# A change to a kernel

A Trainium2 kernel in raw Bass. Each change is traced through the code before it is run; then its result is given, and at the end why.

## The inputs

From the reference program:

~~~python
D_MODEL = 1024
BATCH = 1
SEQ = 512
DEPTH = 1
CTX_LEN = 256
GRID_W = 64
D_MIX = D_MODEL
RW_WIDTH = D_MIX // 2
RW_HEAD = 64
RW_HEADS = RW_WIDTH // RW_HEAD
DECAY_LORA = 64
AAA_LORA = 64
MLA_WIDTH = D_MIX - RW_WIDTH
MLA_HEADS = 8
QK_NOPE = 64
QK_ROPE = 32
QK_DIM = QK_NOPE + QK_ROPE
V_HEAD = MLA_WIDTH // MLA_HEADS
Q_LORA = 384
KV_LORA = 256
AXIS_DIM = QK_ROPE // 2
ROPE_THETA = 10000.0
Q_BLOCK = 128
NORM_EPS = 1e-6
LNX_EPS = 64e-5
ATTN_SCALE = QK_DIM ** -0.5
N_SHIFT = 3 * RW_WIDTH + 2 * DECAY_LORA + 2 * AAA_LORA
MLA_LAT = Q_LORA + KV_LORA + QK_ROPE
D_IN = N_SHIFT + RW_WIDTH + MLA_LAT + MLA_WIDTH
SPLITS = (N_SHIFT, N_SHIFT + RW_WIDTH, N_SHIFT + RW_WIDTH + MLA_LAT)
DEPTH_2 = 4
N_MIXERS = 3
HEAD_DIM = 64
MIX_WIDTH = D_MODEL
A_HEADS = 16
A_KV_HEADS = 4
A_GROUP = A_HEADS // A_KV_HEADS
A_IN = A_HEADS * HEAD_DIM + 2 * A_KV_HEADS * HEAD_DIM + MIX_WIDTH
B_HEADS = MIX_WIDTH // HEAD_DIM
WIN_H = 8
WIN_W = 16
C_HEADS = MIX_WIDTH // (2 * HEAD_DIM)
def setup_inputs(seed=0):
    out = dict(first_inputs(seed))
    for name, value in second_inputs(seed + 1).items():
        if name != "x":
            out[name + "_2"] = value
    return out
def setup_inputs(seed=0):
    import zlib
    import numpy as np
    out = dict(_drawn_inputs(seed))
    spreads = {}
    factors = {'ada_b': 3.98,
     'norm_g': 3.642,
     'rw_w2': 8.0,
     'rw_a0': 8.0,
     'rw_kk': 7.687,
     'rw_ka': 8.0,
     'rw_lnx_g': 8.0,
     'rw_lnx_b': 8.0,
     'mla_q_norm_g': 8.0,
     'mla_kv_norm_g': 8.0,
     'mla_w_uq': 4.961,
     'norm_g_2': 8.0,
     'ada_b_2': 7.901,
     'a_q_g_2': 8.0,
     'a_k_g_2': 8.0,
     'b_q_g_2': 8.0,
     'b_k_g_2': 8.0,
     'b_rpb_2': 8.0,
     'c_q_g_2': 8.0,
     'c_k_g_2': 8.0,
     'c_lam_q1_2': 64.0,
     'c_lam_k1_2': 64.0,
     'c_lam_q2_2': 7.788,
     'c_lam_k2_2': 22.007,
     'c_subln_g_2': 8.0}
    for name, (base, spread) in spreads.items():
        noise = np.random.default_rng([zlib.crc32(name.encode()), seed]).standard_normal(out[name].shape)
        drawn = base * np.exp(spread * noise) if base else spread * noise
        out[name] = jnp.asarray(drawn.astype(out[name].dtype))
    for name, factor in factors.items():
        out[name] = (out[name] * factor).astype(out[name].dtype)
    return out
~~~

## The kernel

This version passes the check below. Parts that the changes do not touch are left out, as marked.

~~~python
import math
from dataclasses import dataclass
from contextlib import ExitStack, contextmanager
import numpy as np
import concourse.bass as bass
from concourse import mybir
F32 = mybir.dt.float32
ALU = mybir.AluOpType
ACT = mybir.ActivationFunctionType
AX = mybir.AxisListType.X
P = 128
D = 1024
KT = D // P
SEQ, CTX = 512, 256
XT, CT = SEQ // P, CTX // P
NT = XT + CT
TOK = SEQ + CTX
GRID = 64
EPS = 1e-6
WCOLS = 512
# ... lines 21 to 46 left out
MASKS = ["up", "low", "up_i", "low_i"] + [f"up{m}" for m in LEVELS] + [f"low{m}" for m in LEVELS] + ["eye"]
# ... lines 48 to 96 left out
    def tick(self, n=1):
        self.count += n
        return self.sem, n
    def now(self):
        return self.sem, self.count
    def at(self, n):
        return self.sem, self.base + n
# ... lines 104 to 152 left out
    def counter(self, name):
        if name not in self.counters:
            self.counters[name] = Counter(self.stack.enter_context(self.nc.semaphore(name)))
        return self.counters[name]
    def bank(self, i, n=1):
        return self.psum[:, 512 * i:512 * (i + n)]
# ... lines 159 to 190 left out
def init_stage(pr):
# ... lines 192 to 197 left out
    with pr.stage() as (block, local):
        @block.sync
        def _(sync):
            sync.dma_start(pr.par[:, :], a["params"]).then_inc(*params_loaded.tick(16))
            sync.dma_start(pr.eye[:, :], a["eye"]).then_inc(*eye_loaded.tick(16))
# ... lines 203 to 233 left out
    last = {}
# ... lines 235 to 243 left out
        last[v] = done
# ... lines 245 to 251 left out
def mod_operands(pr, dve, silu_w, pick, block, step, chunks=1):
# ... lines 253 to 259 left out
    at = 2 * (chunks - 1 - c)
# ... lines 261 to 269 left out
        last = pe.matmul(ps[:, n * f:n * f + n], rows[:, P * f:P * f + P], pick[:, :], start=True, stop=True)
# ... lines 271 to 276 left out
def begin_stage(pr, out_t, bias_col, g_col):
    multiplied, copied, turned, operands = (pr.counter(s) for s in (
        "mod_multiplied", "mod_copied", "mod_turned", "mod_operands"))
    squared, rooted, scaled, flipped, moved_a, moved_v, chained, modulated = (pr.counter(n) for n in (
        "norm_squared", "norm_rooted", "norm_scaled", "norm_turned", "norm_moved_a", "norm_moved_v", "norm_chained",
        "norm_modulated"))
    with pr.stage() as (block, local):
# ... lines 284 to 293 left out
        def _(pe):
            def flip(i):
                pe.wait_ge(*scaled.at(i + 1))
# ... lines 297 to 335 left out
        def _(act):
# ... lines 337 to 345 left out
            def move(i):
                act.wait_ge(*flipped.at(i + 1))
                act.activation(out_t[:, 4:KT, P * i:P * i + P],
                               pr.bank(2 * (i % 2) + 1).rearrange("p (f t) -> p f t", f=4), ACT.Copy).then_inc(*moved_a.tick())
            def copy_rows(c):
# ... lines 351 to 353 left out
                act.activation(rows[:, c % 2, :], pr.bank(4 + c % 2), ACT.Copy).then_inc(*copied.tick())
# ... lines 355 to 383 left out
        def _(dve):
            def scale(i):
# ... lines 386 to 388 left out
                dve.tensor_scalar(xn[:, i % 2, :], pr.X[:, i, :], root[:, i:i + 1], None, ALU.mult).then_inc(*scaled.tick())
# ... lines 390 to 433 left out
def layer_in_stage(pr, layer, kind, ctx_out, q_t, k_t, v_s, z_s, follow=None):
# ... lines 435 to 442 left out
    units = []
# ... lines 444 to 468 left out
    with pr.stage() as (block, local):
# ... lines 470 to 473 left out
        at = 2 * WCOLS + (2 * NT * 64 if rope else 2 * 64)
# ... lines 475 to 605 left out
        def _(act):
            zs = 0
            def move(j):
# ... lines 609 to 620 left out
                act.activation(dst, src, ACT.Copy).then_inc(*moved.tick())
            def take_first(x):
# ... lines 623 to 625 left out
                act.activation(p1, part_of(2 * (plain + x), 0), ACT.Copy).then_inc(*p1_out.tick())
            def read_unit(i):
# ... lines 628 to 639 left out
                elif ck == "v":
                    act.activation(v_dst(t, part), ps(i), ACT.Copy).then_inc(*v_copied.tick())
                else:
                    if zs >= 2:
                        act.wait_ge(*z_gated.at(zs - 1))
                    act.activation(z_s[:, t, WCOLS * part:WCOLS * part + WCOLS], ps(i)[:, :], ACT.Copy, scale=0.5)
                    act.activation(tanh_z[:, zs % 2, :], ps(i)[:, :], ACT.Tanh, scale=0.5).then_inc(*z_read.tick())
# ... lines 647 to 674 left out
        def _(pool):
# ... lines 676 to 700 left out
            def cross_of(i):
# ... lines 702 to 705 left out
                pool.wait_ge(*tables.at(table_order.index(g) + 1))
# ... lines 707 to 761 left out
        def _(dve):
            steps = 0
            zs = 0
# ... lines 765 to 801 left out
            def gained(j):
# ... lines 803 to 810 left out
                dve.wait_ge(*tables.at(table_order.index(g) + 1))
# ... lines 812 to 840 left out
            def gate_of(i):
                nonlocal zs
                c, ck, part, t = units[i]
                dve.wait_ge(*z_read.at(zs + 1))
                zv = z_s[:, t, WCOLS * part:WCOLS * part + WCOLS]
                dve.scalar_tensor_tensor(zv, tanh_z[:, zs % 2, :], 1.0, zv, ALU.add, ALU.mult)\
                    .then_inc(*z_gated.tick())
                zs += 1
# ... lines 849 to 932 left out
def pair_units(pairs):
    units, groups = [], []
    for pair in pairs:
        tiles, group = pair["tiles"], len(groups)
        if pair["joined"]:
            for x in range(2):
                units.append(dict(group=group, at=2 * P * x, joined=True, rows=64, tiles=tiles[2 * x:2 * x + 2]))
        else:
            for x, tile in enumerate(tiles):
                units.append(dict(group=group, at=P * x, joined=False, **tile))
        groups.append(dict(dst=pair["dst"], last=len(units) - 1, z=[t["z"] for t in tiles]))
    return units, groups
def pair_attention(pr, local, pairs, next_mod, spare=None, entry=None):
    (scored, maxed, exped, filled, taken_a, taken_v, summed, scaled, mixed, finished, operands) = (
        pr.counter(s) for s in (
            "at_scored", "at_maxed", "at_exped", "at_turned", "at_moved_a", "at_moved_v", "at_chained", "at_weighted",
# ... lines 949 to 954 stand in the diff
    SIDE, OUT = pr.bank(6), pr.bank(7)
    rows_at = {(2 * c + 2 if n_pairs > 12 else c): c for c in range(6 if next_mod else 0)}
    columns_at = max(rows_at, default=-2) + 1
    gates_at = {g["last"] // 2: x for x, g in enumerate(groups)}
    if spare is None:
        prob = local("prob", [P, 2, 2, TOK])
        prob_t = entry.free[:, 0:24 * P].rearrange("p (x q) -> p x q", x=24)
    else:
        flat = pr.h_t[:, :, :].rearrange("p k t -> p (k t)")
        prob = flat[:, 0:4 * TOK].rearrange("p (u m k) -> p u m k", u=2, m=2)
        prob_t = spare[:, 0:24 * P].rearrange("p (x q) -> p x q", x=24)
    gate_t = local("gate_t", [P, SEQ])
# ... lines 967 to 971 left out
        silu_w, pick = local("silu_wide", [P, KT, 42]), local("pick_rows", [P, 12])
    def joined(i):
        return units[i]["joined"]
    def half_place(m):
        return pr.bank(3 * m, 3)
# ... lines 977 to 997 stand in the diff
            pe.wait_ge(*taken_v.at(steps_before(p) + e + 1))
        def score(i, m, a, b):
            unit = units[i]
            if joined(i):
                tile = unit["tiles"][a // CTX]
                return pe.matmul(score_at(i, m)[:, a:b], tile["q"][m], tile["k"][m], start=True, stop=True)
            return pe.matmul(score_at(i, m)[:, a:b], unit["q"][m], unit["k"][m][:, a:b], start=True, stop=True)
        def score_pair(p):
            c, d = 2 * p, 2 * p + 1
# ... lines 1007 to 1015 stand in the diff
                return
            if p:
# ... lines 1018 to 1047 stand in the diff
        def side_free(p):
            before = [c for at, c in rows_at.items() if at < p]
            if before:
                pe.wait_ge(*rows_taken.at(max(before) + 1))
            if 0 <= columns_at < p:
                pe.wait_ge(*columns_out.at(1))
        def turn_pair(p):
            a, b = 2 * p, 2 * p + 1
# ... lines 1056 to 1086 stand in the diff
                return
            kts = unit["keys"] // P
# ... lines 1089 to 1095 stand in the diff
            if done:
                pe.wait_ge(*gate_out.at(max(done) + 1))
        def sum_rows(p):
            w = pr.weights.get(pe)
            if rows_at[p] == 0:
                pe.wait_ge(*operands.at(2))
            side_free(p)
            wait_gates_out(p)
            mod_row_sums(pe, SIDE, silu_w, w, rows_at[p], 6).then_inc(*rows_done.tick())
# ... lines 1105 to 1112 left out
        if entry:
            entry.second_place(pe)
            pe.wait_ge(*exped.at(2))
            score_alone(1)
        for p in range(n_pairs):
# ... lines 1118 to 1123 left out
                sum_rows(p)
            do_mix(2 * p)
            do_mix(2 * p + 1)
            if p == columns_at:
                side_free(p)
                wait_gates_out(p)
# ... lines 1130 to 1136 stand in the diff
                for t in range(2):
                    cols, x = slice(CTX * t, CTX * t + CTX), 2 * m + t
                    last = act.activation(prob[:, i % 2, m, cols], score_at(i, m)[:, cols], ACT.Exp,
                                          bias=neg_max[:, i % 4, x:x + 1], accum_out=total[:, i % 4, x:x + 1])
                last.then_inc(*exped.tick())
                return
            keys = units[i]["keys"]
            act.activation(prob[:, i % 2, m, 0:keys], score_at(i, m), ACT.Exp, bias=neg_max[:, i % 4, m:m + 1],
                           accum_out=total[:, i % 4, m:m + 1]).then_inc(*exped.tick())
        def take_step(p, e):
            act.wait_ge(*filled.at(steps_before(p) + e + 1))
            if p:
                act.wait_ge(*mixed.at(2 * p))
            dst, src = step_out(0, e)
            act.activation(dst, src, ACT.Copy).then_inc(*taken_a.tick())
# ... lines 1152 to 1165 stand in the diff
                act.activation(pr.mod_sums[:, :, :].rearrange("p (c f) v -> p c f v", c=6),
                               SIDE[:, 0:48].rearrange("p (f c v) -> p c f v", c=6, v=2), ACT.Copy)\
                    .then_inc(*columns_out.tick())
            for e in range(steps(p)):
                take_step(p, e)
            if p in gates_at:
# ... lines 1172 to 1189 stand in the diff
            dve.wait_ge(*exped.at(2 * i + 2))
            if i >= 4:
                dve.wait_ge(*scaled.at(i - 3))
            sums = slice(0, 4 if joined(i) else 2)
            dve.reciprocal(inv[:, i % 4, sums], total[:, i % 4, sums]).then_inc(*summed.tick())
        def take_step(p, e):
            dve.wait_ge(*filled.at(steps_before(p) + e + 1))
            if p:
                dve.wait_ge(*mixed.at(2 * p))
            dst, src = step_out(1, e)
            dve.tensor_copy(dst, src).then_inc(*taken_v.tick())
        def finish(group):
            dve.wait_ge(*mixed.at(groups[group]["last"] + 1))
            dve.wait_ge(*gate_out.at(group + 1))
            dst = groups[group]["dst"]
            out, gate = OUT, gate_t[:, :]
            if units[groups[group]["last"]]["joined"]:
# ... lines 1207 to 1228 stand in the diff
                    beside_second()
                if next_mod:
                    mod_operands(pr, dve, silu_w, pick, 1, operands, 6)
                do_inverse(0)
                do_inverse(1)
            if p in rows_at:
                c = rows_at[p]
                dve.wait_ge(*rows_done.at(c + 1))
                mod_take(dve, mod_rows[:, :], SIDE, c, rows_taken.at(max(c, 1))).then_inc(*rows_taken.tick())
        finish(len(groups) - 1)
    def gpsimd(pool):
        if entry:
            entry.gates(pool)
        for i in range(n):
            pool.wait_ge(*summed.at(i + 1))
            if joined(i):
# ... lines 1245 to 1248 left out
                last.then_inc(*scaled.tick())
                continue
            z = units[i]["z"].rearrange("p (m f) -> p m f", m=2)
            pool.tensor_tensor(z, z, wide(inv[:, i % 4, 0:2], 2, 64), ALU.mult).then_inc(*scaled.tick())
# ... lines 1253 to 1282 left out
def window_pairs(q_t, k_t, v_s, v_mixed, z_s):
    pairs = []
    for j in range(8):
        rows = [slice(64 * m, 64 * m + 64) for m in range(2)]
        head = [slice(64 * (2 * j + m), 64 * (2 * j + m + 1)) for m in range(2)]
        tiles = [dict(window=None, keys=CTX, q=[q_t[s, j, P * t:P * t + P] for s in rows],
                      k=[[k_t[s, j, SEQ:TOK]] for s in rows],
                      v=[[v_s[:, x, h] for x in range(XT, NT)] for h in head],
                      z=z_s[:, t, P * j:P * j + P]) for t in range(XT, NT)]
        pairs.append(dict(pair=j, tiles=tiles, dst=q_t[:, j, SEQ:TOK], shape=lambda x: x))
    for j in range(8):
# ... lines 1294 to 1296 left out
        for t in range(XT):
# ... lines 1298 to 1305 left out
            ks = [near[m] + [k_t[rows[m], j, SEQ:TOK]] for m in range(2)]
            v_near, x = {0: (v_s, 0), 1: (v_mixed, 0), 2: (v_mixed, 1), 3: (v_s, 2)}[t]
            vs = [[v_near[:, x, h], v_near[:, x + 1, h], v_s[:, XT, h], v_s[:, XT + 1, h]] for h in head]
            tiles.append(dict(window=WINDOW_KIND[t], keys=2 * CTX, q=qs, k=ks, v=vs, z=z_s[:, t, P * j:P * j + P]))
# ... lines 1310 to 1313 left out
def window_attention(pr, local, entry, q_t, k_t, v_s, z_s):
    (scored, biased, maxed, exped, filled, emptied, summed, scaled, mixed, finished, operands) = (
        pr.counter(s) for s in (
            "at_scored", "at_weighted", "at_maxed", "at_exped", "at_turned", "at_moved_a", "at_chained", "at_combined",
            "at_mixed", "at_stored", "mod_operands"))
# ... lines 1319 to 1322 left out
    prob_t = scratch[:, 3 * D:5 * D].rearrange("p (u x q) -> p u x q", u=2, x=8)
    pairs = window_pairs(q_t, k_t, v_s, v_mixed, z_s)
    units, groups = [], []
    for pair in pairs:
        for col, tile in enumerate(pair["tiles"]):
            units.append(dict(group=len(groups), pair=pair["pair"], col=col, last=col == len(pair["tiles"]) - 1, **tile))
# ... lines 1329 to 1331 left out
    SPARE, OUT = pr.bank(6), pr.bank(7)
    steps = range(-3, n + 1)
    rows_at = {4 + 2 * c: c for c in range(6)}
    mod_cols_at = max(rows_at)
    def kts(i):
        return units[i]["keys"] // P
    def parts(i):
        return -(-2 * kts(i) // 4)
    fills = {}
    for i in steps:
        for g in range(parts(i) if 0 <= i < n else 0):
            fills["probs", i, g] = len(fills) + 1
        if 1 <= i and units[i - 1]["last"]:
            fills["gate", units[i - 1]["group"]] = len(fills) + 1
# ... lines 1346 to 1353 left out
        return emptied.at(max((x for x in spare_users if x < at), default=0))
    final_unit = {table_of(i): i for i in range(first_x, n)}
    prob, prob2 = local("prob", [P, 3, 2 * CTX]), entry.free[:, 0:4 * CTX].rearrange("p (u k) -> p u k", u=2)
    gate_t = entry.late[0][:, 0:SEQ]
# ... lines 1358 to 1366 left out
    def score(i, m):
        return pr.bank(2 * (i % 3) + m)[:, 0:units[i]["keys"]]
# ... lines 1369 to 1374 left out
    def tensor(pe, part):
        def do_score(i):
            if i >= 3:
                pe.wait_ge(*emptied.at(fills["probs", i - 3, parts(i - 3) - 1]))
            if i in rows_at:
# ... lines 1380 to 1384 left out
                pr.weights.release(scored.at(2 * i + 2))
            sizes = [CTX] if i < first_x else [P, P, CTX]
            for a, size in enumerate(sizes):
                at = sum(sizes[:a])
                for m in range(2):
                    last = pe.matmul(score(i, m)[:, at:at + size], units[i]["q"][m], units[i]["k"][m][a],
                                     start=True, stop=True)
                    if a == len(sizes) - 1:
                        last.then_inc(*scored.tick())
        def do_turn(i):
            pe.wait_ge(*exped.at(2 * i + 2))
            for g in range(parts(i)):
                for x in range(4):
                    kt, m = 2 * g + x // 2, x % 2
                    last = pe.transpose(turned(i, g)[:, P * x:P * x + P], prob_of(i, m)[:, P * kt:P * kt + P],
                                        pr.eye[:, :])
                last.then_inc(*filled.tick())
        def do_mix(i):
            group, col = units[i]["group"], units[i]["col"]
            if i == first_x:
                pe.wait_ge(*blended.at(6))
            if col == 0 and group:
                pe.wait_ge(*finished.at(group))
            for kt in range(kts(i)):
                if kt % 2 == 0:
                    pe.wait_ge(*emptied.at(fills["probs", i, kt // 2]))
                for m in range(2):
                    last = pe.matmul(OUT[64 * m:64 * m + 64, P * col:P * col + P], units[i]["v"][m][kt],
                                     prob_t[:, i % 2, 2 * kt + m, :], start=(kt == 0), stop=(kt == kts(i) - 1))
            last.then_inc(*mixed.tick())
        def do_gate(group):
            at = fills["gate", group]
            pe.wait_ge(*scaled.at(groups[group]["last"] + 1))
            pe.wait_ge(*before(at))
            for x, z in enumerate(groups[group]["z"]):
                last = pe.transpose(SPARE[:, P * x:P * x + P], z, pr.eye[:, :])
# ... lines 1421 to 1428 left out
        for i in range(n + 1):
# ... lines 1430 to 1433 left out
            if i >= 1:
                if units[i - 1]["last"]:
                    do_gate(units[i - 1]["group"])
                do_mix(i - 1)
            if i == mod_cols_at:
                pe.wait_ge(*maxed.at(2 * max(rows_at) + 2))
# ... lines 1440 to 1443 left out
    def scalar(act, part):
        def do_exp(i, m):
            act.wait_ge(*maxed.at(2 * i + m + 1))
            old = i - 2 if m else i - 3
            if old >= 0:
                act.wait_ge(*filled.at(fills["probs", old, parts(old) - 1]))
            act.activation(prob_of(i, m)[:, 0:units[i]["keys"]], score(i, m), ACT.Exp, bias=neg_max[:, i % 4, m:m + 1],
                           accum_out=total[:, i % 4, m:m + 1]).then_inc(*exped.tick())
        def take_turned(i, g):
# ... lines 1453 to 1455 left out
            act.activation(prob_t[:, i % 2, 4 * g:4 * g + 4, :], turned(i, g).rearrange("p (x q) -> p x q", q=P),
                           ACT.Copy).then_inc(*emptied.tick())
        def take_gate(group):
            act.wait_ge(*filled.at(fills["gate", group]))
            if group:
                act.wait_ge(*finished.at(group))
            width = P * len(groups[group]["z"])
            act.activation(gate_t[:, 0:width], SPARE[:, 0:width], ACT.Copy).then_inc(*emptied.tick())
        if part == "first":
            for i in range(2):
                do_exp(i, 0)
                do_exp(i, 1)
# ... lines 1468 to 1471 left out
        for i in range(n + 1):
# ... lines 1473 to 1475 left out
            if 1 <= i and units[i - 1]["last"]:
                take_gate(units[i - 1]["group"])
            if i == mod_cols_at:
                act.wait_ge(*filled.at(fills["mod_cols"]))
                act.activation(pr.mod_sums[:, :, :].rearrange("p (c f) v -> p c f v", c=6),
                               SPARE[:, 0:48].rearrange("p (f c v) -> p c f v", c=6, v=2), ACT.Copy)\
# ... lines 1482 to 1485 left out
    def vector(dve, part, beside_second=None):
        def do_max(i, m):
            dve.wait_ge(*scored.at(2 * i + m + 1))
            if i >= first_x:
                dve.wait_ge(*masked.at(2 * table_of(i) + m + 1))
                near = score(i, m)[:, 0:256]
                dve.tensor_tensor(near, near, table(table_of(i))[:, m, :], ALU.add).then_inc(*biased.tick())
                dve.wait_ge(*biased.at(biased_by(i) + m - 1))
            last = dve.tensor_reduce(neg_max[:, i % 4, m:m + 1], score(i, m), AX, ALU.max, negate=True)
            if i in rows_at:
                half = slice(256 * m, 256 * m + 256)
                last = mod_take(dve, mod_rows[:, half], beside(i, m), rows_at[i], maxed.at(2 * i - 2))
            last.then_inc(*maxed.tick())
        def do_inverse(i):
            dve.wait_ge(*exped.at(2 * i + 2))
            if i >= 4:
                dve.wait_ge(*scaled.at(i - 3))
            dve.reciprocal(inv[:, i % 4, :], total[:, i % 4, :]).then_inc(*summed.tick())
        def finish(group):
            dve.wait_ge(*mixed.at(groups[group]["last"] + 1))
            dve.wait_ge(*emptied.at(fills["gate", group]))
            width, shape = P * len(groups[group]["z"]), groups[group]["shape"]
            dve.tensor_tensor(groups[group]["dst"], shape(OUT[:, 0:width]), shape(gate_t[:, 0:width]), ALU.mult)\
                .then_inc(*finished.tick())
# ... lines 1510 to 1536 left out
    def gpsimd(pool):
# ... lines 1538 to 1553 left out
        def scale(i):
            pool.wait_ge(*summed.at(i + 1))
            z = units[i]["z"].rearrange("p (m f) -> p m f", m=2)
            pool.tensor_tensor(z, z, wide(inv[:, i % 4, :], 2, 64), ALU.mult).then_inc(*scaled.tick())
# ... lines 1558 to 1602 left out
def out_homes(local, tiles, z_s, k_t, v_s):
    def flat(x):
        return x[:, :, :].rearrange("p a b -> p (a b)")
    keys, values = flat(k_t), flat(v_s)
    wide_keys = k_t.shape[1] == KT
    size = KT // 2 * WCOLS // 2
# ... lines 1609 to 1617 left out
def out_sevens(pr, tiles, m_t, homes):
# ... lines 1619 to 1660 left out
    def seven_products(pe, c, p, w, beside=lambda at: None):
# ... lines 1662 to 1673 left out
        pe.wait_ge(*left_summed.at(4 * left_order.index(p) + 4))
# ... lines 1675 to 1686 left out
    def take_first(act, x):
# ... lines 1688 to 1690 left out
        act.activation(p1, part(unit(x) + 1, 0), ACT.Copy).then_inc(*p1_out.tick())
# ... lines 1692 to 1711 left out
def layer_out_stage(pr, m_t, z_s, k_t, v_s):
# ... lines 1713 to 1716 left out
    with pr.stage() as (block, local):
# ... lines 1718 to 1740 left out
        def _(act):
            act.wait_ge(*spread.at(1))
            act.activation(gate[:, :], pr.bank(0, 2), ACT.Copy).then_inc(*gates_copied.tick())
# ... lines 1744 to 1786 left out
def out_norm_stage(pr, tiles, m_t, bias_col, g_col, next_bank, columns=False, ctx_2=False):
    projected, gated, added = (pr.counter(s) for s in ("out_projected", "out_gated", "out_added"))
    spread, gates_copied = pr.counter("gate_spread"), pr.counter("gates_copied")
    (squared, rooted, scaled, flipped, normed_a, normed_v, chained, modulated) = (pr.counter(s) for s in (
        "norm_squared", "norm_rooted", "norm_scaled", "norm_turned", "norm_moved_a", "norm_moved_v", "norm_chained",
        "norm_modulated"))
# ... lines 1793 to 1800 left out
    with pr.stage() as (block, local):
# ... lines 1802 to 1804 left out
        ss, half, root = (local(x, [P, NT]) for x in ("sum_squares", "minus_half", "root"))
# ... lines 1806 to 1816 left out
        def _(pe):
            def flip(j):
                pe.wait_ge(*scaled.at(j + 1))
# ... lines 1820 to 1900 left out
        def _(dve):
            def scale(j):
# ... lines 1903 to 1905 left out
                dve.tensor_scalar(xn[:, j % 2, :], pr.X[:, order[j], :], root[:, j:j + 1], None, ALU.mult)\
                    .then_inc(*scaled.tick())
# ... lines 1908 to 1953 left out
        def _(pool):
# ... lines 1955 to 1959 left out
            def root_of(j):
# ... lines 1961 to 1963 left out
                pool.tensor_tensor(root[:, c], ss[:, c], half[:, c], ALU.pow).then_inc(*rooted.tick())
# ... lines 1965 to 1968 left out
            for c in range(2):
                for i, t in enumerate(tiles):
# ... lines 1971 to 1977 left out
                    if c == 1:
                        if ctx_2:
# ... lines 1980 to 1982 left out
                            pool.tensor_tensor(fn_root[:, f], fn_ss[:, f], half[:, f], ALU.pow).then_inc(*fn_rooted.tick())
# ... lines 1984 to 2011 left out
def late_turns(pr, tiles, o_s, z_s, m_t, head_norm, square):
    squared, summed, rooted, normed, gated, turned, moved = (pr.counter(s) for s in (
        "sub_squared", "sub_summed", "sub_rooted", "sub_chained", "late_gated", "late_turned", "late_moved"))
    gain, sums, keep, half, root = head_norm
# ... lines 2016 to 2043 left out
    def gpsimd(pool):
        pool.wait_ge(*summed.at(3))
        pool.tensor_tensor(root[:, slot, :], sums[:, slot, :], half[:, :], ALU.pow).then_inc(*rooted.tick())
# ... lines 2047 to 2053 left out
def out_seven_stage(pr, tiles, m_t, z_s, k_t, v_s, bias_col, g_col, next_bank, columns=False, turns=None):
    projected, gated, added = (pr.counter(s) for s in ("out_projected", "out_gated", "out_added"))
    spread, gates_copied = pr.counter("gate_spread"), pr.counter("gates_copied")
    (squared, rooted, scaled, flipped, normed_a, normed_v, chained, modulated) = (pr.counter(s) for s in (
        "norm_squared", "norm_rooted", "norm_scaled", "norm_turned", "norm_moved_a", "norm_moved_v", "norm_chained",
        "norm_modulated"))
# ... lines 2060 to 2065 left out
    with pr.stage() as (block, local):
# ... lines 2067 to 2069 left out
        ss, half, root = (local(x, [P, NT]) for x in ("sum_squares", "minus_half", "root"))
# ... lines 2071 to 2080 left out
        def _(pe):
            def flip(j):
                pe.wait_ge(*scaled.at(j + 1))
# ... lines 2084 to 2168 left out
        def _(dve):
# ... lines 2170 to 2177 left out
            def scale(j):
# ... lines 2179 to 2181 left out
                dve.tensor_scalar(xn[:, j % 2, :], pr.X[:, tiles[j], :], root[:, j:j + 1], None, ALU.mult)\
                    .then_inc(*scaled.tick())
# ... lines 2184 to 2238 left out
        def _(pool):
# ... lines 2240 to 2252 left out
            def root_of(j):
# ... lines 2254 to 2256 left out
                pool.tensor_tensor(root[:, c], ss[:, c], half[:, c], ALU.pow).then_inc(*rooted.tick())
# ... lines 2258 to 2312 left out
        at = 2 * NC * CH + NC * HEAD + XC * HEAD
# ... lines 2314 to 2337 left out
def shift_stage(pr, us, gate_s, masks, lora_w, ones, lnx, b):
# ... lines 2339 to 2365 left out
        at = P * ((2 * q + row) % 4)
# ... lines 2367 to 2390 left out
    with pr.stage() as (block, local):
# ... lines 2392 to 2433 left out
        def _(act):
            def gate(f):
# ... lines 2436 to 2440 left out
                act.activation(gate_s[:, g, :], gate_s[:, g, :], ACT.Copy, scale=0.5).then_inc(*tanhed.tick())
            act.wait_ge(*cleared.at(1))
            for r in range(2):
                act.wait_ge(*projected.at(r + 1))
                act.activation(padded[:, r, 1:1 + SEQ], x_ps(0, r), ACT.Copy).then_inc(*copied.tick())
# ... lines 2446 to 2632 left out
        at = 5 * big + small * i
        b[name] = work[:, at:at + small].rearrange("p (d c t) -> p d c t", d=2, c=XC)
    at = 0
# ... lines 2636 to 2645 left out
def rwkv_prepare_stage(pr, p, us, lora, ones, b, lnx, gate_s, mix_t, latent):
# ... lines 2647 to 2666 left out
    units = LATENTS[p]
# ... lines 2668 to 2671 left out
    finished = [x for x, u in enumerate(units)
# ... lines 2673 to 2686 left out
    def turn_bank(x):
        return pr.bank(3 if x % 2 else 2)
# ... lines 2689 to 2692 left out
    with pr.stage() as (block, local):
        norm = local("kk_norm", [P, 2 * NT])
        half = local("minus_half", [P, 2 * NT])
# ... lines 2696 to 2698 left out
        def _(act):
# ... lines 2700 to 2720 left out
            def take(x):
# ... lines 2722 to 2724 left out
                if kind == "z":
                    act.activation(latent["z" if p else "z_early"][t], ps, ACT.Copy, scale=0.5).then_inc(*z_read.tick())
# ... lines 2727 to 2743 left out
                act.activation(rows[:, x % 2, 0:w], ps[:, 0:w], ACT.Copy, scale=root[:, x % 2, :]).then_inc(*normed.tick())
# ... lines 2745 to 2755 left out
            if p == 0:
                act.activation(gate_rows[:, 0, :], pr.bank(7), ACT.Copy).then_inc(*mod_copied.tick())
            exponentials(0)
            if p == 0:
                act.wait_ge(*mod_multiplied.at(1))
                act.activation(gate_rows[:, 1, :], pr.bank(1), ACT.Copy).then_inc(*mod_copied.tick())
# ... lines 2762 to 2771 left out
        def _(pool):
            pool.memset(half[:, :], -0.5).then_inc(*pool_chained.tick())
            pool.wait_ge(*pool_chained.at(1))
            pool.wait_ge(*norms.at(2))
            pool.tensor_tensor(norm[:, :], norm[:, :], half[:, :], ALU.pow).then_inc(*rooted.tick())
            if p:
                pool.wait_ge(*y_squared.at(1))
                pool.tensor_tensor(stat[:, 3, :], stat[:, 1, :], half[:, 0:XC], ALU.pow).then_inc(*y_rooted.tick())
            for x in lat:
# ... lines 2781 to 2786 left out
                pool.tensor_tensor(root[:, x % 2, :], ss[:, x % 2, :], half[:, 0:1], ALU.pow).then_inc(*lat_rooted.tick())
# ... lines 2788 to 3005 left out
def blocks(x, m, odd):
    return x.rearrange("p c (b two m) -> p c b two m", two=2, m=m)[:, :, :, int(odd), :]
def rwkv_core_stage(pr, p, masks, b):
# ... lines 3009 to 3029 left out
    eye = masks[:, MASKS.index("eye"), :]
# ... lines 3031 to 3038 left out
    steps = [(li, m, bi) for li, m in enumerate(LEVELS[1:]) for bi in range(4)]
# ... lines 3040 to 3045 left out
    with pr.stage() as (block, local):
# ... lines 3047 to 3063 left out
        def _(pe):
# ... lines 3065 to 3091 left out
            def finish(i):
# ... lines 3093 to 3099 left out
                products(B + i % 2, x_s, b["inv_t"], i, half=1 - d).then_inc(*p_done.tick())
# ... lines 3101 to 3193 left out
        def _(dve):
            for i in v_jobs:
# ... lines 3196 to 3200 left out
                if name == "nt":
# ... lines 3202 to 3206 left out
                    dve.wait_ge(*taken_v.at(v_jobs.index(i) + 1))
                    dve.tensor_tensor(t, src, wide(single(first, 1 - d), 1, len(chunks)), ALU.mult).then_inc(*begun.tick())
                    dve.wait_ge(*begun.now())
                    dve.tensor_tensor(t, t, wide(single(eye, 1 - d), 1, len(chunks)), ALU.add).then_inc(*begun.tick())
# ... lines 3211 to 3254 left out
        def _(act):
            for i in a_jobs:
                job = jobs[i]
                act.wait_ge(*multiplied.at(i + 1))
                act.activation(out(job), job_ps(i, job), ACT.Copy).then_inc(*taken_a.tick())
            for i, (li, m, bi) in enumerate(steps):
# ... lines 3261 to 3265 left out
                act.activation(x_s[:, d, a:e, :], step_ps(X + i % 2, e - a, CH), ACT.Copy).then_inc(*x_out.tick())
            for n in range(CC, NC):
                for d in range(2):
                    act.wait_ge(*y_done.at(nth(n - CC, d)))
                    act.activation(b["y"][:, d, orders[d][n], :], scan_ps(Y, d), ACT.Copy).then_inc(*y_out.tick())
        @block.gpsimd
        def _(pool):
            for d in range(2):
                t = b["inv_t"][:, d, :, :].rearrange("p c (s two) -> p c s two", two=2)[:, :, :, d]
                pool.tensor_copy(t, wide(single(eye, d), 1, NC)).then_inc(*identity.tick())
            for i in v_jobs:
                job = jobs[i]
                if job[0] == "nt":
                    name = ("up" if job[1] == 0 else "low") + str(LEVELS[1])
                    pool.wait_ge(*taken_v.at(v_jobs.index(i) + 1))
                    a, e = job[2][0], job[2][-1] + 1
                    pool.tensor_tensor(b["levels"][0][:, job[1], a:e, :], out(job),
                                       wide(masks[:, MASKS.index(name), :], 1, e - a), ALU.mult).then_inc(*levelled.tick())
# ... lines 3284 to 3320 left out
        pair_attention_stage(pr, pairs, next_mod=True, spare=kept)
def mla_heads_stage(pr, latent, q_t, k_t, v_s, mix_t, b, lnx, gate_s):
# ... lines 3323 to 3331 left out
    units = [("q", t) for t in range(XT)] + [("kv", t) for t in range(NT)]
    n = len(units)
    scale = QK ** -0.5
    with pr.stage() as (block, local):
# ... lines 3336 to 3361 left out
        def _(pe):
# ... lines 3363 to 3372 left out
            for i, (kind, t) in enumerate(units):
# ... lines 3374 to 3379 left out
                half = wn // 2
# ... lines 3381 to 3552 left out
def diff_units(q_t, k_t, v_s):
    units = []
    for queries in (range(XT, NT), range(XT)):
        keys = range(NT) if queries[0] < XT else range(XT, NT)
# ... lines 3557 to 3564 left out
def diff_attention(pr, local, entry, layer, units, o_s, z_s, m_t, head_norm):
    (scored, maxed, exped, filled, emptied, inverted, ratioed, combined, mixed, stored, operands) = (
        pr.counter(s) for s in (
            "at_scored", "at_maxed", "at_exped", "at_turned", "at_moved_a", "at_chained", "at_weighted", "at_combined",
            "at_mixed", "at_stored", "mod_operands"))
# ... lines 3570 to 3574 left out
    TURN, OUT = pr.bank(6), pr.bank(7)
    steps = range(-2, n + 1)
# ... lines 3577 to 3580 left out
    def kts(i):
# ... lines 3582 to 3598 left out
    prob_t = entry.rows[:, 0:2 * TOK].rearrange("p (u x q) -> p u x q", u=2, x=NT)
# ... lines 3600 to 3606 left out
    gain, sums, keep, half, root = head_norm
    first_places = {(1, 0): 1, (1, 1): 3, (2, 1): 5}
    def score(i, m, a=0, b=TOK):
        slot = (2 * i + m) % 3
        if (i, m) in first_places:
            return pr.bank(first_places[i, m])[:, a:b]
        return pr.bank(2 * slot, 2)[:, a:b]
# ... lines 3614 to 3623 left out
    def tensor(pe, part):
        def do_score(i):
            keys = units[i]["keys"]
# ... lines 3627 to 3699 left out
    def scalar(act, part):
        def do_exp(i, m):
            keys = units[i]["keys"]
            act.wait_ge(*maxed.at(2 * i + m + 1))
            if m == 0 and i >= 3:
                act.wait_ge(*filled.at(fills["probs", i - 3, parts(i - 3) - 1]))
            if m == 1 and i >= 2:
                act.wait_ge(*combined.at(i - 1))
            if i == 3 and m:
                entry.gates(act)
            dst = second_prob(i, keys) if m else prob[:, i % 3, 0:keys]
            act.activation(dst, score(i, m, 0, keys), ACT.Exp, bias=neg_max[:, i % 4, m:m + 1],
                           accum_out=total[:, i % 4, m:m + 1]).then_inc(*exped.tick())
# ... lines 3713 to 3751 left out
    def vector(dve, part, beside_second=None):
        def do_max(i, m):
            keys = units[i]["keys"]
            dve.wait_ge(*scored.at(2 * i + m + 1))
            dve.tensor_reduce(neg_max[:, i % 4, m:m + 1], score(i, m, 0, keys), AX, ALU.max, negate=True)\
                .then_inc(*maxed.tick())
# ... lines 3758 to 3762 left out
        def combine(i):
            keys = units[i]["keys"]
# ... lines 3765 to 3881 left out
    pr = Program(nc, args, out)
    a = args
    pr.X = pr.keep("x_tiles", [P, NT, D])
    pr.h_t = pr.keep("h_t", [P, KT, TOK])
    pr.par = pr.keep("params", [P, NPARAM])
    pr.eye = pr.keep("eye", [P, P])
    pr.silu_c = pr.keep("silu_c", [P, 32])
    pr.mu_self = pr.keep("mu_self", [P, SHIFT_TILES])
    pr.half_w0a0 = pr.keep("half_w0a0", [P, 16])
    pr.one_ka = pr.keep("one_ka", [P, 4])
    pr.ones = pr.keep("ones_column", [P, 2])
    pr.mod_sums = pr.keep("mod_sums", [P, 24, 2])
    pr.modulation = pr.keep("modulation", [P, 24, 2])
    pr.norm_scale = pr.keep("norm_scale", [P, 8, 2])
    pr.lam = pr.keep("lam", [P, 8])
    pr.rpb_pad = nc.dram_tensor("rpb_pad", [16 * 15 * P], F32)
    pr.x_aside = nc.dram_tensor("x_aside", [P, NT * D], F32)
    pr.rpb_wide = nc.dram_tensor("rpb_wide", [16 * 15 * QCOLS * SPAN], F32)
    pr.weights = Weights(pr)
# ... lines 3901 to 3945 left out
~~~

## The check

Each version is built for the chip and then run in the instruction-level simulator with its race detector on. The run must end, and the outputs must be finite and agree with the reference within bounds. A version can fail by a data race, a semaphore race, a deadlock, NaN or inf, wrong values, a read of memory that it has not written, or a refusal by the build. The simulator fills memory that was never written with NaN and refuses most reads of bytes that still belong to an earlier tile. The race detector takes semaphore waits and drains, with what follows from them, as order. Queue order serves between TensorE's matmuls and transposes, except in the row-tile case below; on another engine it does not order a compute instruction's write after an earlier compute instruction's read, whatever the distance. It also counts as data races, when nothing orders them, two engines on one PSUM bank and 32-partition quadrant, reads included; two matmuls from different row tiles of one tiling mode into one bank and quadrant; and two Pool instructions in which different Q7 cores both read or both write the same 16 partitions, the cores being counted from each operand's start partition. A wait on an engine's compute instruction covers its earlier compute instructions. Most reads of SBUF or PSUM bytes last written under another tensor's name are refused, padding included.

## Change 1, to the kernel above

~~~diff
--- before.py
+++ after.py
@@ -949,6 +949,7 @@
             "at_mixed", "at_stored", "mod_operands"))
     gate_out, columns_out = pr.counter("sub_gated"), pr.counter("mod_copied")
     rows_done, rows_taken, columns_done = pr.counter("mod_multiplied"), pr.counter("mod_taken"), pr.counter("mod_turned")
+    gates_turned = pr.counter("gates_turned")
     units, groups = pair_units(pairs)
     n, n_pairs = len(units), len(units) // 2
     by_rows = units[0]["rows"] == 64
@@ -977,21 +978,27 @@
     def score_at(i, m):
         if entry and i == 0 and m:
             return pr.bank(2, 2)[:, 0:TOK]
-        size = SEQ if joined(i) else TOK
-        return half_place(m)[:, size * (i % 2):size * (i % 2) + size]
+        if joined(i):
+            return half_place(m)[:, 2 * SEQ * (i % 2):][:, 0:SEQ]
+        return half_place(m)[:, TOK * (i % 2):TOK * (i % 2) + TOK]
     def blocks_of(i):
         if joined(i):
             return [(m, CTX * t + P * kt) for m in range(2) for kt in range(2) for t in range(2)]
-        return [(m, P * kt) for kt in range(units[i]["keys"] // P) for m in range(2)]
-    def turned_at(i, x):
-        return len(blocks_of(i)) * (i % 2) + x
+        kts = range(units[i]["keys"] // P)
+        if i % 2:
+            return [(m, P * kt) for m in (1, 0) for kt in kts]
+        return [(m, P * kt) for kt in kts for m in range(2)]
+    def turned_at(i, m, at):
+        return len(blocks_of(i)) * (i % 2) + blocks_of(i).index((m, at))
+    def turn_bank(half, e):
+        return pr.bank(((0, 5, 1), (3, 4, 2))[half][e])
     def steps(p):
         return 2 if joined(2 * p) else 3
     def steps_before(p):
         return sum(steps(x) for x in range(p))
     def step_out(half, e):
-        x = 8 * e + 4 * half
-        return prob_t[:, x:x + 4, :], half_place(half)[:, SEQ * e:SEQ * e + SEQ].rearrange("p (x q) -> p x q", q=P)
+        return (prob_t[:, 8 * e:8 * e + 8, 64 * half:64 * half + 64],
+                turn_bank(half, e).rearrange("p (x q) -> p x q", q=64))
     def tensor(pe, part):
         def wait_taken(p, e):
             pe.wait_ge(*taken_a.at(steps_before(p) + e + 1))
@@ -1007,9 +1014,9 @@
             if joined(c):
                 for i in (c, d):
                     if p:
-                        wait_taken(p - 1, i - c)
+                        wait_taken(p - 1, i - c if joined(2 * p - 1) else 2 * (i - c))
                     for a in range(0, SEQ, CTX):
-                        for m in range(2):
+                        for m in (1, 0):
                             last = score(i, m, a, a + CTX)
                             if a:
                                 last.then_inc(*scored.tick())
@@ -1018,30 +1025,37 @@
                 wait_taken(p - 1, 0)
             if by_rows:
                 for a in (0, 256):
-                    for m in range(2):
+                    for m in (1, 0):
                         score(c, m, a, a + 256)
-            else:
-                for m in range(2):
-                    score(c, m, 0, 512)
+                if p:
+                    wait_taken(p - 1, 1)
+                score(c, 1, 512, 768)
+                if p:
+                    wait_taken(p - 1, 2)
+                score(c, 0, 512, 768)
+                for m in (1, 0):
+                    score(d, m, 0, 256).then_inc(*scored.tick())
+                for a in (256, 512):
+                    for m in (1, 0):
+                        last = score(d, m, a, a + 256)
+                        if a == 512:
+                            last.then_inc(*scored.tick())
+                return
+            score(c, 1, 0, 512)
             if p:
                 wait_taken(p - 1, 1)
-            for m in range(2):
-                score(c, m, 512, 768)
-            for m in range(2):
-                score(d, m, 0, 256).then_inc(*scored.tick())
+            score(c, 1, 512, 768)
+            score(d, 1, 0, 256).then_inc(*scored.tick())
+            score(c, 0, 0, 512)
             if p:
                 wait_taken(p - 1, 2)
-            if by_rows:
-                for m in range(2):
-                    score(d, m, 256, 512)
-                for m in range(2):
-                    score(d, m, 512, 768).then_inc(*scored.tick())
-            else:
-                for m in range(2):
-                    score(d, m, 256, 768).then_inc(*scored.tick())
+            score(c, 0, 512, 768)
+            score(d, 0, 0, 256).then_inc(*scored.tick())
+            for m in (1, 0):
+                score(d, m, 256, 768).then_inc(*scored.tick())
         def score_alone(i):
             for a in (0, 256, 512):
-                for m in range(2):
+                for m in (1, 0):
                     last = score(i, m, a, a + 256)
                     if a == 512:
                         last.then_inc(*scored.tick())
@@ -1056,31 +1070,41 @@
             blocks = [prob[:, i % 2, m, at:at + P] for i in (a, b) for m, at in blocks_of(i)]
             zs = groups[gates_at[p]]["z"] if p in gates_at else []
             def wait_gates():
-                pe.wait_ge(*scaled.at(b + 1))
+                pe.wait_ge(*scaled.at(b))
                 if gates_at[p]:
-                    pe.wait_ge(*gate_out.at(gates_at[p]))
+                    pe.wait_ge(*finished.at(gates_at[p]))
                 side_free(p)
             pe.wait_ge(*exped.at(2 * a + 2))
-            for x, block in enumerate(blocks):
-                e, half, at = x // 8, x // 4 % 2, P * (x % 4)
+            low = [turn_bank(0, x // 8)[:, 64 * (x % 8):64 * (x % 8) + 64] for x in range(len(blocks))]
+            high = [turn_bank(1, x // 8)[:, 64 * (x % 8):64 * (x % 8) + 64] for x in range(len(blocks))]
+            low += [SIDE[:, 64 * x:64 * x + 64] for x in range(len(zs))]
+            high += [OUT[:, 256 + 64 * x:256 + 64 * x + 64] for x in range(len(zs))]
+            for x, block in enumerate(blocks + zs):
                 if x == 8:
+                    pe.wait_ge(*exped.at(2 * b + (2 if joined(b) else 1)))
+                if x == 16:
                     pe.wait_ge(*exped.at(2 * b + 2))
-                if x == len(blocks) - 8 and zs:
+                if x == len(blocks):
                     wait_gates()
-                    for y, z in enumerate(zs):
-                        pe.transpose(SIDE[:, P * y:P * y + P], z, pr.eye[:, :])
-                last = pe.transpose(half_place(half)[:, SEQ * e + at:SEQ * e + at + P], block, pr.eye[:, :])
-                if x % 8 == 7:
+                if x == len(blocks) + len(zs) - 1:
+                    pe.wait_ge(*scaled.at(b + 1))
+                pe.transpose(low[x], block[0:64, :], pr.eye[0:64, 0:64])
+                last = pe.transpose(high[x], block[64:128, :], pr.eye[64:128, 64:128])
+                if x < len(blocks) and x % 8 == 7:
                     last.then_inc(*filled.tick())
+            if zs:
+                last.then_inc(*gates_turned.tick())
         def do_mix(i):
             unit = units[i]
             wait_taken(i // 2, steps(i // 2) - 1 if i % 2 else steps(i // 2) - 2)
             if unit["at"] == 0 and unit["group"]:
                 pe.wait_ge(*finished.at(unit["group"]))
+            if i % 2 == 0 and i // 2 in gates_at:
+                pe.wait_ge(*gate_out.at(gates_at[i // 2] + 1))
             if joined(i):
                 for kt in range(2):
                     for m in range(2):
-                        x = turned_at(i, 4 * m + 2 * kt)
+                        x = turned_at(i, m, P * kt)
                         last = pe.matmul(OUT[64 * m:64 * m + 64, unit["at"]:unit["at"] + CTX], unit["tiles"][0]["v"][m][kt],
                                          prob_t[:, x:x + 2, :].rearrange("p x q -> p (x q)"), start=(kt == 0), stop=(kt == 1))
                 last.then_inc(*mixed.tick())
@@ -1089,7 +1113,7 @@
             for kt in range(kts):
                 for m in range(2):
                     last = pe.matmul(OUT[64 * m:64 * m + 64, unit["at"]:unit["at"] + P], unit["v"][m][kt],
-                                     prob_t[:, turned_at(i, 2 * kt + m), :], start=(kt == 0), stop=(kt == kts - 1))
+                                     prob_t[:, turned_at(i, m, P * kt), :], start=(kt == 0), stop=(kt == kts - 1))
             last.then_inc(*mixed.tick())
         def wait_gates_out(p):
             done = [x for at, x in gates_at.items() if at <= p]
@@ -1130,7 +1154,7 @@
                 mod_columns(pe, SIDE[:, 0:48], mod_rows, pick).then_inc(*columns_done.tick())
     def scalar(act, part):
         def do_exp(i, m):
-            act.wait_ge(*maxed.at(2 * i + m + 1))
+            act.wait_ge(*maxed.at(2 * i + 2 - m))
             if i >= 2:
                 act.wait_ge(*filled.at(steps_before(i // 2 - 1) + steps(i // 2 - 1) - (0 if i % 2 else 1)))
             if joined(i):
@@ -1152,14 +1176,18 @@
         def take_gate(group):
             if group:
                 act.wait_ge(*finished.at(group))
-            act.activation(gate_t[:, :], SIDE, ACT.Copy).then_inc(*gate_out.tick())
+            act.wait_ge(*gates_turned.at(group + 1))
+            by_halves = gate_t[:, :].rearrange("p (x h q) -> p h x q", h=2, q=64)
+            act.activation(by_halves[:, 0, :, :], SIDE[:, 0:256].rearrange("p (x q) -> p x q", q=64), ACT.Copy)
+            act.activation(by_halves[:, 1, :, :], OUT[:, 256:512].rearrange("p (x q) -> p x q", q=64), ACT.Copy)\
+                .then_inc(*gate_out.tick())
         if part == "first":
+            do_exp(0, 1)
             do_exp(0, 0)
-            do_exp(0, 1)
         if part != "rest":
             return
+        do_exp(1, 1)
         do_exp(1, 0)
-        do_exp(1, 1)
         for p in range(n_pairs):
             if 0 <= columns_at == p - 1:
                 act.wait_ge(*columns_done.at(1))
@@ -1172,18 +1200,18 @@
                 take_gate(gates_at[p])
             if p + 1 < n_pairs:
                 for i in (2 * p + 2, 2 * p + 3):
-                    for m in range(2):
+                    for m in (1, 0):
                         do_exp(i, m)
     def vector(dve, part, beside_second=None):
         def do_max(i, m):
-            dve.wait_ge(*scored.at(2 * i + m + 1))
+            dve.wait_ge(*scored.at(2 * i + 2 - m))
             if joined(i):
                 dve.tensor_reduce(neg_max[:, i % 4, 2 * m:2 * m + 2],
                                   score_at(i, m).rearrange("p (t k) -> p t k", t=2), AX, ALU.max, negate=True)\
                     .then_inc(*maxed.tick())
                 return
             if i % 2:
-                dve.wait_ge(*exped.at(2 * i + m - 1))
+                dve.wait_ge(*exped.at(2 * i - m))
             dve.tensor_reduce(neg_max[:, i % 4, m:m + 1], score_at(i, m), AX, ALU.max, negate=True)\
                 .then_inc(*maxed.tick())
         def do_inverse(i):
@@ -1207,22 +1235,24 @@
                 out, gate = (x.rearrange("p (j q) -> p j q", j=2) for x in (out, gate))
             dve.tensor_tensor(dst, out, gate, ALU.mult).then_inc(*finished.tick())
         if part == "first":
+            do_max(0, 1)
             do_max(0, 0)
-            do_max(0, 1)
             return
+        do_max(1, 1)
         do_max(1, 0)
-        do_max(1, 1)
         for p in range(n_pairs):
             if p - 1 in gates_at:
                 finish(gates_at[p - 1])
             if p:
                 do_inverse(2 * p)
+            take_step(p, 0)
+            if p:
                 do_inverse(2 * p + 1)
-            for e in range(steps(p)):
+            for e in range(1, steps(p)):
                 take_step(p, e)
             if p + 1 < n_pairs:
                 for i in (2 * p + 2, 2 * p + 3):
-                    for m in range(2):
+                    for m in (1, 0):
                         do_max(i, m)
             if p == 0:
                 if beside_second:
~~~

### Trace

1. The hunks in order.
 - A new semaphore `gates_turned` is created.
 - `score_at`: joined odd units move to column 1024 of each half, which is bank 2 or 5. `blocks_of` puts m=1 first for non-joined odd units. `turned_at` becomes a lookup. `turn_bank` gives low banks (0,5,1) and high banks (3,4,2). `step_out` writes 64-query halves of eight `prob_t` slots.
 - `score_pair` and `score_alone`: m=1 is scored first, with new waits on `taken`.
 - `turn_pair`: each block is turned by two 64-row transposes. Gates go to SIDE (bank 6) and OUT[256:512] (bank 7). The waits on `scaled`, `finished` and `exped` change.
 - `do_mix`: a wait on `gate_out` is added and `prob_t` is indexed by the lookup.
 - `do_exp`, `do_max` and their callers use the order m=1, m=0.
 - `take_gate`: two copies after `gates_turned`.
 - DVE: `take_step(p, 0)` moves between the two inverses.

2. Non-joined layout, 768 keys. Unit c has m=0 in bank 0 and bank 1 lower, and m=1 in bank 3 and bank 4 lower. Unit d has m=0 in bank 1 upper and bank 2, and m=1 in bank 4 upper and bank 5. The pair has 24 blocks, 8 per step at 64 columns, so each bank is exactly full (512 fp32). Step 0 overwrites banks 0 and 3 (only c) after `exped.at(2 * a + 2)`. Step 1 overwrites 5 and 4 (c m=1, d m=1) after `exped.at(2b+1)`; exponentials now run m=1 first, so that count is (b,1). Step 2 overwrites 1 and 2 after `exped.at(2b+2)`. Sources: x=8..11 are c's last blocks, x=12..15 are d's first four, all m=1 by `for m in (1, 0) for kt in kts`. Every source is covered.

3. Could the two row tiles meet in one bank? Low and high banks differ in each step: 0/3, 5/4, 1/2. Bank 5 gets scores from rows 64..127 when `by_rows`, then low transposes from rows 0..63. Between them stands the exp wait, and before the next scores the wait on `taken`. Bank 2 is the mirror case with the same waits. This closes.

4. Scores of the next pair. `score(c, 1, 0, 512)` writes bank 3 after taken step 0. Banks 4 and 5 are written after step 1, and banks 1 and 2 after step 2. `score(c, 0, 0, 512)` writes bank 0, also after step 0. In the `by_rows` branch `score(c, 1, 512, 768)` follows step 1 and `score(c, 0, 512, 768)` follows step 2. Ticks come as (d,1,first), (d,0,first), then the two ends: (c,1), (c,0), (d,1), (d,0). `scored.at(2 * i + 2 - m)` gives 2i+1 for m=1 and 2i+2 for m=0. This agrees, and the first tick comes after the last write to shared bank 4.

5. Does DVE read a bank that ACT is reading? Max of odd i, map m, shares a bank with exp of i-1, map m. That exp is number 2(i-1)+1 for m=1, which is 2i-1, and 2i for m=0. `exped.at(2 * i - m)` gives exactly these. The step reads are split, ACT on 0/5/1 and DVE on 3/4/2. DVE's max of c m=1 reads 3 and 4 while ACT may still read bank 1, so there is no overlap. This closes.

6. Joined layout. c uses banks 0 and 3; d uses banks 2 and 5. Step 0 turns into 0 and 3. Step 1 turns into 5 and 4 after `exped.at(2 * b + 2)`. After a non-joined pair, c waits for step 0 and d for step `2 * (i - c)` = 2, which covers banks 5 and 2. After a joined pair, d waits for step 1, which covers bank 5. Slots: `blocks_of` has t innermost, so `turned_at(i, m, P * kt)` and the next slot are t=0,1, as `x:x + 2` needs. This closes.

7. Transposed data. `block[0:64, :]` with a 64x64 identity gives [128 keys, 64 queries], queries 0..63, stored at `64 * half` with half 0. The high part takes `pr.eye[64:128, 64:128]`, which starts at the same partition as its input. Shapes agree.

8. Gate columns in OUT. In a non-joined group of four tiles, the gate pair holds the units at columns 256 and 384, while 0:256 hold the former pair's sums. The transposes write 256:512 after `finished.at(gates_at[p])`, so the previous group's DVE read is over. By the Trainium skill's PSUM page a fresh start clears bits and not data, so finished sums in 0:256 survive. ACT reads after `gates_turned.at(group + 1)`, and `do_mix(2p)` waits `gate_out` before writing bank 7. DVE's `finish` waits on `gate_out` as well. The loop's lines 1118 to 1123 are left out, so the place of `turn_pair` in it is not visible.

9. Can the new waits lock? `finish(g-1)` runs at the head of DVE's iteration after the gate pair, needing only `mixed` and `gate_out` of that earlier pair. DVE's `take_step(p, 0)` needs only step 0's fill, which PE issues before any wait on `scaled`. `do_inverse(2p+1)` then feeds Pool, and PE's wait on `scaled` comes after all fills. No cycle appears.

10. Who writes the z tiles that are transposed? Pool, under `scaled`, one tick per unit. Before, `pe.wait_ge(*scaled.at(b + 1))` stood ahead of all gate transposes. Now `wait_gates` has `scaled.at(b)` and only `if x == len(blocks) + len(zs) - 1` waits for `scaled.at(b + 1)`. Non-joined, b=3: zs[0..2] belong to units 0..2, covered by count 3; zs[3] belongs to unit 3, covered by count 4. Good.

11. Is a joined group the same? `pair_units` gives joined unit x the tiles `tiles[2 * x:2 * x + 2]`, and the group z list is all four tiles. Take a joined pair with a=2p, b=2p+1. Tiles 0 and 1 belong to a; tiles 2 and 3 belong to b. There are 16 blocks, so the gates are x=16..19. At x=16 PE waits `scaled.at(b)`, which covers units up to a. At x=18 it transposes zs[2], a tile of unit b. The wait `scaled.at(b + 1)` comes only at x=19.

12. Does something else order that read after Pool's write? Pool starts unit b after `summed.at(b + 1)`, ticked by DVE's `do_inverse(b)`. PE's other waits here are `exped.at(2 * b + 2)`, `finished` of the earlier group and `side_free`. None follows from Pool's work on unit b; `exped` precedes it instead. Pool's joined lines 1245 to 1248 are left out, but the tick is `last.then_inc(*scaled.tick())` once per unit, after several instructions, and the inverses taken are `slice(0, 4 if joined(i) else 2)`, two maps by two tiles. So Pool's in-place write of zs[2] and PE's read of it are unordered.

13. Are joined pairs really made? The builder of those pairs is left out. The change itself handles `joined(2 * p - 1)` against a non-joined predecessor, and `finish` handles a joined group, so the branch appears live.

14. Weighing. Bank reuse, counts, slot order and gate columns close. The one open access is PE's transpose of zs[2] in a joined group against Pool's scaling of it. No wait orders the pair on any schedule, so the race detector should report it; a late Pool would also give an unscaled gate. The forecast is a data race, with the unseen pair builder the main doubt.

Verdict before the run: it fails with a data race (chance of passing: 7 in 100).

### Result

The version deadlocked.

~~~text
DeadlockException: Deadlock detected!
simulate(): machine quiescent with 25 timeline(s) still parked — deadlock:
  core 0 I-10260: parked on SemWait { wait: SyncWait { sync_type: semaphore, id: 208, ant_name: Some("at_weighted"), wait_mode: sem_ge_imm, wait_value: Some(2), wait_reg: None }, receive_overhead_ns: 29 }
  core 0 I-11085: parked on SemWait { wait: SyncWait { sync_type: semaphore, id: 204, ant_name: Some("at_turned"), wait_mode: sem_ge_imm, wait_value: Some(3), wait_reg: None }, receive_overhead_ns: 8 }
  core 0 I-11267: parked on SemWait { wait: SyncWait { sync_type: semaphore, id: 204, ant_name: Some("at_turned"), wait_mode: sem_ge_imm, wait_value: Some(3), wait_reg: None }, receive_overhead_ns: 7 }
  core 0 I-11481: parked on SemWait { wait: SyncWait { sync_type: semaphore, id: 207, ant_name: Some("at_chained"), wait_mode: sem_ge_imm, wait_value: Some(1), wait_reg: None }, receive_overhead_ns: 35 }
[cut]
~~~

## Trying a fix

The message, cut after four of 25 entries, shows PE's `at_weighted` wait for 2, two `at_turned` waits for 3 and Pool's `at_chained` wait for 1. `at_weighted` is `scaled`, so 2 is `scaled.at(b + 1)` with b=1. A pair without gates has `zs` empty, so the added line `if x == len(blocks) + len(zs) - 1:` fires at x=23, before the third fill; step 9 missed this. ACT and DVE stop in `take_step(0, 2)`. DVE reaches `do_inverse(0)` only later, so Pool cannot tick `scaled`. The wait must exist only with gates, and precede the first tile of unit b: in a joined group that is zs[2], steps 11 and 12's separate race. One condition supplies both and keeps the split wait.

~~~diff
--- before.py
+++ after.py
@@ -1087,5 +1087,5 @@
                 if x == len(blocks):
                     wait_gates()
-                if x == len(blocks) + len(zs) - 1:
+                if zs and x == len(blocks) + len(zs) - (2 if joined(b) else 1):
                     pe.wait_ge(*scaled.at(b + 1))
                 pe.transpose(low[x], block[0:64, :], pr.eye[0:64, 0:64])
~~~

Pair 0 without gates now issues all three fills, so the takes finish and both inverses feed Pool. Gate pairs wait after every fill; DVE's inverses there need only step 0. The joined wait comes at x=18, before zs[2] is read. Remaining risks are a second fault behind the deadlock: the unseen PE loop against `finished.at(gates_at[p])`, the entry's bank 2 and 3 scores, or a row-tile race. The recounted banks and counts favour a pass. Chance of passing: 77 in 100.

The patched version passed the check.

The run confirms that the deadlock is gone and that the check reports no other fault in the patched version; that version was not run on a chip. The patch cures the fault and gives up no part of the change. Its joined half was not tested alone, and it rests on Pool's joined lines and the builder of joined pairs, which are left out. The forecast's "need only step 0" is too narrow: `do_inverse` also waits for `exped.at(2 * i + 2)` and, from unit 4, for `scaled.at(i - 3)`.

## Why change 1 failed

The deciding rule comes from the code: a wait must not need an increment that lies behind one which the waiting engine issues only after that wait. Before the change, `if x == len(blocks) - 8 and zs:` kept PE from waiting on `scaled` at all in pairs without gates. The same waits would hang a chip: the Trainium skill's page on debugging hangs lists unsatisfiable semaphore waits as a cause.

The trace in hindsight. Step 9 went wrong. It closed the deadlock question with "PE's wait on `scaled` comes after all fills", which holds only where `zs` is not empty. It also let `do_inverse(2p+1)` feed Pool early, although that call stands under `if p:`; pair 0 has its inverses after the step loop. Its claim that `take_step(p, 0)` needs only step 0's fill is also too narrow, since from pair 1 on that call waits for `mixed.at(2 * p)`.

Step 10 evaluated `len(blocks) + len(zs) - 1` only for four gate tiles and not for the other value that the code prints, `if p in gates_at else []`. A non-joined group of four tiles has its last unit at 3, so with such a first group the gates fall in pair 1 and pair 0 has none.

Steps 11 and 12 found a second fault that the printed code supports, as far as it can be judged without the left-out lines. The failing run did not show it, as the deadlock stopped that run. In the patched version the wait falls at x=18 for a joined group, ahead of the read of zs[2]. Step 14 named that access rightly. It was wrong to call it the one open point and to forecast a data race, since the deadlock stops the run first.

To carry over. When a wait is placed by an index computed from a list's length inside a loop over joined lists, evaluate it for the empty list and for the first trip. Then check that what the wait needs does not depend, directly or through other engines, on an increment that the waiting engine issues only after the wait.
